# A change to a kernel

A Trainium2 kernel in raw Bass. Each change is traced through the code before it is run; then its result is given, and at the end why.

## The inputs

From the reference program:

~~~python
D_MODEL = 2048
BATCH = 1
SEQ = 256
DEPTH = 1
DEC_BATCH = 8
DEC_SEQ = 4
PAST_LEN = 1024
PAGE_SIZE = 128
MLSTM_HEADS = 8
MLSTM_DH = 128
MLSTM_W = MLSTM_HEADS * MLSTM_DH
MLSTM_CHUNK = 64
MOBA_HEADS = 8
MOBA_DH = 128
MOBA_W = MOBA_HEADS * MOBA_DH
MOBA_BLOCK = 256
MOBA_TOPK = 3
MOBA_QCHUNK = 32
N_MEM = 256
XATTN_HEADS = 4
XATTN_DH = 128
XATTN_W = XATTN_HEADS * XATTN_DH
D_FF = -(-8 * D_MODEL // (3 * 256)) * 256
NORM_EPS = 1e-6
IN_SPLITS = (MLSTM_W, MLSTM_W, MLSTM_W, MLSTM_W, 2 * MLSTM_HEADS, MOBA_W, MOBA_W, MOBA_W, D_MODEL, D_MODEL)
IN_WIDTH = sum(IN_SPLITS)
IN_OFFSETS = tuple(sum(IN_SPLITS[:i + 1]) for i in range(len(IN_SPLITS) - 1))
kernel_name = 'hybrid_mlstm_moba_xattn_decode_step'
~~~

The reference program's inputs, by name, type and shape:

~~~text
x_prompt: float32 [1, 256, 2048]
x_sample: float32 [8, 4, 2048]
cache_k: float32 [1, 80, 128, 8, 128]
cache_v: float32 [1, 80, 128, 8, 128]
cache_mem_k: float32 [1, 8, 256, 4, 128]
cache_mem_v: float32 [1, 8, 256, 4, 128]
state_C: float32 [1, 8, 8, 128, 128]
state_n: float32 [1, 8, 8, 128]
state_m: float32 [1, 8, 8]
page_table: int32 [8, 8]
mem_prompt: float32 [1, 256, 2048]
norm_mix: float32 [1, 2048]
w_in: float32 [1, 2048, 11280]
b_if: float32 [1, 16]
mh_gain: float32 [1, 1024]
w_proj_m: float32 [1, 1024, 2048]
w_proj_a: float32 [1, 1024, 2048]
w_out: float32 [1, 2048, 2048]
norm_xattn: float32 [1, 2048]
norm_mem: float32 [1, 2048]
w_xq: float32 [1, 2048, 512]
w_xk: float32 [1, 2048, 512]
w_xv: float32 [1, 2048, 512]
w_xo: float32 [1, 512, 2048]
norm_ffn: float32 [1, 2048]
w_ffn_gate: float32 [1, 2048, 5632]
w_ffn_up: float32 [1, 2048, 5632]
w_ffn_down: float32 [1, 5632, 2048]
norm_final: float32 [2048]
~~~

## The kernel

This version passes the check below. Parts that the changes do not touch are left out, as marked.

~~~python
import numpy as np
import concourse.bass as bass
from concourse import mybir
from contextlib import ExitStack
F32 = mybir.dt.float32
F32R = mybir.dt.float32r
I32 = mybir.dt.int32
ACT = mybir.ActivationFunctionType
ALU = mybir.AluOpType
AX = mybir.AxisListType.X
ds = bass.ds
P = 128
D = 2048
KT = D // P
TP, NB, TS = 256, 8, 4
NS = NB * TS
NT = TP + NS
H, DH = 8, 128
XH = 4
FF = 5632
PAGES, PAST = 8, 1024
BLOCKS = 4
# ... lines 23 to 28 stand in the diff
W_IF = 4 * H * DH
W_QA = W_IF + 2 * H
W_GM = W_QA + 3 * H * DH
W_GA = W_GM + D
SLOTS = 3
UNIT = KT * 256
# ... lines 35 to 37 left out
def constants():
    at = np.arange(P)
# ... lines 40 to 52 left out
    c["bmask"] = (s[:, None] // TS == np.arange(NB)[None, :]) * 1.0
    c["lastm"] = (s[:, None] == TS * np.arange(NB)[None, :] + TS - 1) * 1.0
    slope = 2.0 ** (-8.0 * np.arange(1, H + 1) / H)
    c["slopes"] = np.repeat(slope[None], P, 0)
    c["rank"] = np.repeat(np.arange(1.0, BLOCKS + 1)[None], P, 0)
    blob = np.zeros((P, CW), np.float32)
    o = 0
# ... lines 60 to 79 stand in the diff
        plan["convs"] += iters * convs
# ... lines 81 to 94 stand in the diff
    def half(self, c):
        return (self.conv0 + c) % 2
    def bank(self, t):
        return (self.tile0 + t) % 2
    def evacs(self, i, t):
        return i * (self.tiles // 2) + (self.tile0 + t) // 2
# ... lines 101 to 103 left out
def hold(eng, sem, value):
    if not (isinstance(value, int) and value <= 0):
        eng.wait_ge(sem, value)
        eng.nop(nofuse=True)
class Chain:
    def __init__(self, eng, sem):
        self.eng, self.sem, self.base, self.k, self.i, self.per = eng, sem, 0, 0, 0, 0
    def loop(self, i, per):
        if isinstance(self.i, int) and self.i == 0 and self.per == 0:
            self.base += self.k
        self.i, self.per, self.k = i, per, 0
    def end(self, n):
        assert self.k == self.per, (self.k, self.per)
        self.base += n * self.per
        self.i, self.per, self.k = 0, 0, 0
    def run(self, ins):
        ins.then_inc(self.sem, 1)
        self.k += 1
    def sync(self):
        self.eng.wait_ge(self.sem, self.i * self.per + (self.base + self.k))
def build(nc, a, o):
    N_PHYS = a["cache_k"].shape[1]
    plan = dict(loads=[0] * SLOTS, reads=[0] * SLOTS, convs=0, tiles=0)
    two = (1, 2)
    p_in = Phase(plan, 1, [(2, 1), (1, 1)], 0, 0)
# ... lines 129 to 138 stand in the diff
    p_mem = Phase(plan, 1, [two] * 4, 8, 8)
    p_xq = Phase(plan, 1, [two] * 2, 4, 4)
    p_xk = Phase(plan, 1, [(1, 1)] * 2, 0, 0)
    p_xv = Phase(plan, 1, [(1, 1)] * 2, 0, 0)
    p_xo = Phase(plan, 1, [two] * 2, 4, 0)
    p_up, p_dn = [], []
    for _ in range(2):
# ... lines 146 to 148 left out
    with ctx:
        arena_at = (nc.sbuf_base + 31) // 32 * 32
        top = [arena_at]
        def at(name, shape, offset, dt=F32):
            return nc.alloc_sbuf_tensor_at(name, shape, dt, offset=offset)
        def put(name, shape, dt=F32):
            off = top[0]
            n = 4 * int(np.prod(shape[1:]))
            top[0] = off + (n + 31) // 32 * 32
            assert top[0] <= nc.sbuf_usable_end, (name, top[0])
            return at(name, shape, off, dt)
        def sem(name):
            return ctx.enter_context(nc.semaphore(name))
        raw = [put(f"raw{s}", [P, UNIT]) for s in range(SLOTS)]
# ... lines 163 to 171 left out
        K = {}
# ... lines 173 to 182 left out
        top[0] = free0
# ... lines 184 to 186 left out
        top[0] = ha0
        htmp = put("m_htmp", [P, 2, NT])
        gT = at("m_gT", [16, NT], ha0)
        arow = at("m_arow", [H, 2, NT], ha0)
# ... lines 191 to 210 left out
        ntA = put("m_ntA", [P, 2, NB])
        top[0] = s0
        qs, ks = put("a_qs", [P, H, NS]), put("a_ks", [P, H, NS])
        Vs = put("a_Vs", [NS, H, P])
        aq, ak, av = [put(f"a_{n}T", [P, 2, NT]) for n in "qkv"]
        pX, pXT = put("a_P", [P, 2, 384]), put("a_PT", [P, 2, 384])
# ... lines 217 to 234 stand in the diff
        ut = put("x_tmp", [P, 2, NT])
        top[0] = s0
        memT = put("c_memT", [P, KT, MEM])
        top[0] = ha0
        mkT, mvT = put("c_mkT", [P, XH, MEM]), put("c_mvT", [P, XH, MEM])
        mKt, mVt = put("c_mKtok", [P, 2, XH * DH]), put("c_mVtok", [P, 2, XH * DH])
        top[0] = s0
# ... lines 242 to 246 left out
        top[0] = free0
        xq = put("c_qT", [P, XH, NT])
        xKT = [put(f"c_KT{n}", [P, 4, P]) for n in range(2)]
        xST, xDP, xPTs = [put(f"c_{n}", [P, 2, P]) for n in ("ST", "Ps", "PTs")]
        top[0] = free0
# ... lines 252 to 254 left out
        B = [ctx.enter_context(nc.psum_tensor(f"bank{b}", [P, 512], F32)) for b in range(8)]
        G = B[0:2]
# ... lines 257 to 259 left out
        def sems(prefix, names):
            return [sem(prefix + n) for n in names.split()]
        const_in, ones_set, params_in, outs = sems("", "const_in ones_set params_in small_outputs_stored")
        landed = [sem(f"raw_landed{s}") for s in range(SLOTS)]
        slot_read = [sem(f"slot_read{s}") for s in range(SLOTS)]
        hi_ready, gemm_done = sems("", "hi_ready gemm_done")
        evac_done = [sem(f"evac_done{b}") for b in range(2)]
        tp_done, tp_even, tp_odd, gains_t, gains_set = sems("", "tp_done tp_even_copied tp_odd_copied gains_transposed gains_set")
        sq_ready, sq_used, ms_ready, ln_ready, r_ready, nt_ready, nh_ready, xn_ready = sems(
            "norm_", "sq_ready sq_used ms_ready ln_ready r_ready tmp_ready hi_ready xn_ready")
        dch, ach, pch = sems("", "dve_order act_order pool_order")
# ... lines 271 to 289 stand in the diff
            "kv_transposed kv_copied kv_stored scores x_ready p_ready p_scaled p_transposed "
            "pt_copied pv s_scores_done s_copied s_rows s_x_ready "
            "s_p_ready s_p_scaled s_p_transposed s_pt_copied s_pv ctx_ready ctx_hi ctx_lo xo_added")
        f_a, f_hi, f_lo = sems("f_", "a_ready hi lo")
        y_r, y_out = sems("y_", "rows_ready stored")
# ... lines 295 to 307 left out
        def _(sp):
            sp.dma_start(blob[:], a["blob"]).then_inc(const_in, 16)
            def load(ph, i, u, dst, src):
                s = ph.slot(u)
                hold(sp, slot_read[s], ph.reads(i, u))
                sp.dma_start(dst, src).then_inc(landed[s], 16)
            def full(ph, u):
                return raw[ph.slot(u)][:].rearrange("p (k c) -> p k c", c=256)
            xp = a["x_prompt"].rearrange("b (t p) d -> (b t) p d", p=P)
            for t in range(2):
                sp.dma_start(raw[0][:, t * D:(t + 1) * D], xp[t]).then_inc(landed[0], 16)
            sp.dma_start(raw[1][0:NS, 0:D], a["x_sample"].rearrange("b t d -> (b t) d")).then_inc(landed[1], 16)
            for n, name in enumerate(("norm_mix", "norm_xattn", "norm_mem", "norm_ffn")):
                sp.dma_start(grow[16 * n:16 * n + 16, :], a[name].rearrange("l (k p) -> (l k) p", p=P)).then_inc(params_in, 16)
            sp.dma_start(grow[64:80, :], a["norm_final"].rearrange("(k p) -> k p", p=P)).then_inc(params_in, 16)
            sp.dma_start(grow[80:88, :], a["mh_gain"].rearrange("l (k p) -> (l k) p", p=P)).then_inc(params_in, 16)
            sp.dma_start(bif[:], a["b_if"].rearrange("l (k a) -> (l k) a", a=1)).then_inc(params_in, 16)
            sp.dma_start(n0raw[:], a["state_n"].rearrange("l b h d -> (l b h) d")).then_inc(params_in, 16)
            sp.dma_start(m0bc[:], a["state_m"].rearrange("l b h -> (l b h)").partition_broadcast(P)).then_inc(params_in, 16)
            sp.wait_ge(m_zero, 1)
            for t in range(TS):
                sp.dma_start(m0tok[t:NS:TS, 2, :], a["state_m"][0]).then_inc(params_in, 16)
# ... lines 330 to 333 left out
            def mo_(i):
                for u, part in enumerate((2, 0, 1)):
                    load(p_mo, i, u, full(p_mo, u), w_in[:, :, ds(i * 256 + (W_QA + part * H * DH), 256)])
            ml(0)
            with sp.Fori(1, 4) as i:
                ml(i)
            with sp.Fori(0, 4) as i:
                mo_(i)
            sp.wait_ge(a_s1, 1)
# ... lines 343 to 361 stand in the diff
            with sp.Fori(0, 8) as i:
                load(p_mx, i, 0, full(p_mx, 0), w_in[:, :, ds(i * 256 + W_GM, 256)])
                load(p_mx, i, 1, full(p_mx, 1), w_in[:, :, ds(i * 256 + W_GA, 256)])
                load(p_mx, i, 2, full(p_mx, 2)[:, 0:8], w_pm[:, :, ds(i * 256, 256)])
                sp.dma_start(full(p_mx, 2)[:, 8:16], w_pa[:, :, ds(i * 256, 256)]).then_inc(landed[p_mx.slot(2)], 16)
            with sp.Fori(0, 4) as i:
# ... lines 368 to 371 left out
            sp.dma_start(raw[0][:, D:2 * D], mp[1]).then_inc(landed[0], 16)
# ... lines 373 to 392 left out
        def _(gp):
# ... lines 394 to 401 left out
            def load_c(i):
                for hh in range(2):
                    gp.dma_start(C0[:, hh, :, :], cs[:, ds(2 * i + hh, 1), :, :].rearrange("k h b v -> k (h b) v")).then_inc(m_c0in, 16)
# ... lines 405 to 440 left out
            for t in range(3):
                gp.wait_ge(tp_even, 9 + 2 * t + 2)
                gp.wait_ge(tp_odd, 8 + 2 * t + 2)
                dst = yp[t] if t < 2 else o["y_sample"].rearrange("b t d -> (b t) d")
# ... lines 445 to 453 left out
        def _(act):
# ... lines 455 to 493 left out
            def ml_evac(i, t):
                u, hh = t // 2, t % 2
                act.wait_ge(gemm_done, p_ml.conv(i, t + 1))
                src = G[p_ml.bank(t)][:, 0:NT]
# ... lines 498 to 502 left out
            def ml_attn(p, j):
                if j == 0:
# ... lines 505 to 507 left out
                    for hh in range(2):
                        nc.scalar.activation(X[:, hh, 0:P], X[:, hh, 0:P], ACT.Exp, bias=ng[:, 0, hh:hh + 1])
                        nc.scalar.activation(X[:, hh, P:384], X[:, hh, P:384], ACT.Exp, bias=ng[:, 1, hh:hh + 1])
                        nc.scalar.activation(X[0:32, hh, 384:416], X[0:32, hh, 384:416], ACT.Exp,
                                             bias=ng[0:32, 2, hh:hh + 1]).then_inc(m_w, 1)
                if j == 1:
# ... lines 514 to 517 left out
                    for hh in range(2):
                        src = tok3(B[7 - hh])
# ... lines 520 to 536 left out
            def ml_body(i, gemm, attn):
                for j in range(8):
# ... lines 539 to 546 left out
                    if gemm and j == 5:
                        act.wait_ge(m_vtr, i + 1)
                        for hh in range(2):
                            src = tok3(B[6 + hh])
# ... lines 551 to 560 left out
            def mo_evac(i, t):
                u, hh = t // 2, t % 2
                act.wait_ge(gemm_done, p_mo.conv(i, t + 1))
                src = G[p_mo.bank(t)]
# ... lines 565 to 568 left out
            def tok_copy(transposed, n, banks, dst, copied):
                act.wait_ge(transposed, n)
                for hh in range(2):
                    src = tok3(banks[hh])
# ... lines 573 to 575 left out
            def mo_attn(p, j):
# ... lines 577 to 588 left out
                if j == 4:
                    act.wait_ge(a_tmp, p + 1)
                    nc.scalar.activation(hah[:, ds(2 * p, 2), 0:TP], atmp[:], ACT.Copy).then_inc(a_hi, 1)
                if j == 5:
                    act.wait_ge(a_ks, 48 * p + 48)
            def mo_body(i, gemm, attn):
                for j in range(6):
                    if gemm:
                        hi(p_mo, i, j // 2, j, src256(p_mo.slot(j // 2), j % 2))
                        if j == 2 and not attn:
                            act.wait_ge(m_c0s, 128)
                            act.wait_ge(m_cps, 64)
# ... lines 601 to 607 left out
                    if gemm and j == 5:
                        wait(act, a_vs, 48 * i)
                        wait(act, a_vcp, i)
                        tok_copy(a_vtr, i + 1, (B[4], B[5]), vst, a_vc)
            mo_body(0, True, False)
# ... lines 613 to 635 stand in the diff
                nc.scalar.activation(sg[:, t, :], G[p_mx.bank(t)][:, 0:NT], ACT.Exp, scale=-1.0).then_inc(evac_done[p_mx.bank(t)], 1)
            def mx_body(i):
                for j in range(6):
                    hi(p_mx, i, j // 2, j, src256(p_mx.slot(j // 2), j % 2))
# ... lines 640 to 646 left out
            for q in range(4):
                a_copy(xh[:, 4 * q:4 * q + 4, :], U[:, 4 * q:4 * q + 4, :]).then_inc(x_uhi, 1)
# ... lines 649 to 651 left out
            for n in (0, 2, 4, 6):
                act.wait_ge(tp_done, 9 + n + 1)
                t, k4 = n // 4, n % 4
                a_copy(memT[:, 4 * k4:4 * k4 + 4, t * P:(t + 1) * P], B[2 + n % 4][:].rearrange("p (k c) -> p k c", c=P)).then_inc(tp_even, 1)
# ... lines 656 to 659 left out
            for j in range(10):
                if j < 8:
                    hi(p_mem, 0, j // 2, j, src256(p_mem.slot(j // 2), j % 2))
                if j >= 2:
                    act.wait_ge(gemm_done, p_mem.conv(0, j - 1))
                    t = j - 2
                    a_copy((mvT, mkT)[t // 4][:, t % 4, :], G[p_mem.bank(t)][:, 0:MEM]).then_inc(evac_done[p_mem.bank(t)], 1)
            for n in range(4):
                act.wait_ge(c_kvt, n + 1)
                a_copy((mVt, mKt)[n // 2][:, n % 2, :], B[2 + n][:]).then_inc(c_kvc, 1)
# ... lines 670 to 731 left out
        def _(dve):
# ... lines 733 to 802 left out
            def c_add(p, hh):
                dve.wait_ge(m_cdec, 2 * p + hh + 1)
                for q in range(2):
                    half = C0[:, hh, 4 * q:4 * q + 4, :].rearrange("p b v -> p (b v)")
# ... lines 807 to 928 left out
            nc.vector.tensor_copy(noutS[:], B[2][0:64, 0:P]).then_inc(m_no, 1)
            nc.vector.tensor_copy(noutP[:], B[2][0:H, P:2 * P]).then_inc(m_no, 1)
            def mo_attn(p, j):
# ... lines 932 to 950 left out
                if j == 4:
# ... lines 952 to 954 left out
                    nc.vector.tensor_tensor(hal[:, pair, 0:TP], atmp[:], hah[:, pair, 0:TP].bitcast(F32), ALU.subtract).then_inc(a_lo, 1)
# ... lines 956 to 965 left out
            dc.loop(3, MO_DVE)
            mo_body(4, False, True)
            dc.end(4)
            def k_copies(kts, tr_sem, ss_sem, mine, base, i):
                for n in range(1, 16, 2):
# ... lines 971 to 1018 stand in the diff
            def mx_tail(i, j):
                dve.wait_ge(x_p, i * 2 + (j + 1))
                dc.run(nc.vector.tensor_tensor(ut[:, 0, :], B[2 + 2 * j][:, 0:NT], sg[:, j, :], ALU.mult))
                dc.run(nc.vector.tensor_tensor(ut[:, 1, :], B[3 + 2 * j][:, 0:NT], sg[:, 2 + j, :], ALU.mult))
                dc.sync()
                nc.vector.tensor_tensor(U[:, ds(i * 2 + j, 1), :], ut[:, 0:1, :], ut[:, 1:2, :], ALU.add).then_inc(x_pe, 2)
                dve.wait_ge(x_pe, 4 * i + (2 * j + 6))
            nc.vector.engine_nop().then_inc(x_pe, 4)
# ... lines 1027 to 1043 left out
            def add_to_x(ph, i, t, conv, m):
                dve.wait_ge(gemm_done, ph.conv(i, conv + 1))
                nc.vector.tensor_tensor(xT[:, m, :], xT[:, m, :], G[ph.bank(t)][:, 0:NT].unsqueeze(1), ALU.add).then_inc(evac_done[ph.bank(t)], 1)
# ... lines 1047 to 1131 left out
            def up_mul(f, i, t):
                dve.wait_ge(gemm_done, p_up[f].conv(i, t + 3))
                nc.vector.tensor_tensor(fa[:, t, :], fg[:, t, :], G[p_up[f].bank(t + 2)][:, 0:NT], ALU.mult).then_inc(f_a, 1)
                nc.vector.engine_nop().then_inc(evac_done[p_up[f].bank(t + 2)], 1)
# ... lines 1136 to 1138 left out
            def up_body(f, i, first):
                for j in range(4):
                    if j < 2 and not first:
                        up_mul(f, i - 1, j)
                    lo(p_up[f], i, j // 2, j, src256(p_up[f].slot(j // 2), j % 2))
                    if j == 3 and not first:
                        up_lo(f, i - 1)
                up_sig(f, i)
                if not first:
# ... lines 1148 to 1154 stand in the diff
                dc.end(FH // 2 - 1)
                up_mul(f, FH // 2 - 1, 0)
                up_mul(f, FH // 2 - 1, 1)
                up_lo(f, FH // 2 - 1)
                ph = p_dn[f]
                def dn_body(i, first):
# ... lines 1161 to 1180 left out
        def _(pe):
            mm = nc.tensor.matmul
            def tile(ph, i, u, c, t, n=NT, reads=1):
                s, half, bank = ph.slot(u), ph.half(c), ph.bank(t)
                pe.wait_ge(slot_read[s], ph.reads(i, u, c % 2 + 1))
# ... lines 1186 to 1196 left out
            def one(out, lhsT, rhs, start=True, stop=True):
                return mm(out, lhsT, rhs, start=start, stop=stop)
            def tr(out, src):
                n = src.shape[0]
                return nc.tensor.transpose(out, src, ident[0:n, 0:n])
# ... lines 1202 to 1324 left out
            pe.wait_ge(m_n, 4)
            pe.wait_ge(m_tmp, 8)
            tr(B[2][0:64, 0:P], nnew[:])
            tr(B[2][0:H, P:2 * P], nP[:]).then_inc(m_nt, 1)
            def mo_attn(p, j):
                if j == 2:
                    pe.wait_ge(evac_done[p_mo.bank(4)], p_mo.evacs(p, 4) + 1)
                    pe.wait_ge(evac_done[p_mo.bank(5)], p_mo.evacs(p, 5) + 1)
                    pe.wait_ge(m_no, 2)
# ... lines 1334 to 1352 left out
                if j == 5:
                    pe.wait_ge(a_kc, p + 1)
# ... lines 1355 to 1362 left out
                        pe.wait_ge(evac_done[p_mo.bank(0)], p_mo.evacs(i, 0) + 1)
                        pe.wait_ge(evac_done[p_mo.bank(1)], p_mo.evacs(i, 1) + 1)
                        rows((B[4], B[5]), av, 0).then_inc(a_vtr, 1)
            mo_body(0, True, False)
# ... lines 1367 to 1438 stand in the diff
                    tile(p_mx, i, j // 2, j, j)
                for j in range(2):
                    c = 4 + j
                    half = p_mx.half(c)
                    pe.wait_ge(slot_read[p_mx.slot(2)], p_mx.reads(i, 2, j + 1))
# ... lines 1444 to 1451 left out
                    pe.drain().then_inc(x_p, 1)
# ... lines 1453 to 1456 left out
            pe.wait_ge(landed[0], p_min.landed(0, 0))
# ... lines 1458 to 1465 left out
            pe.drain().then_inc(slot_read[0], 1)
# ... lines 1467 to 1495 left out
            for h in range(XH):
                for m in range(2):
                    last = one(B[6 + h // 2][:, (h % 2) * TP:(h % 2 + 1) * TP], mVt[:, m, h * P:(h + 1) * P], xPT[:, h, m * MEM:(m + 1) * MEM],
                               start=m == 0, stop=m == 1)
                if h % 2:
                    last.then_inc(c_pv, 1)
            pe.wait_ge(c_ctx, 2)
# ... lines 1503 to 1514 stand in the diff
            tr(B[2][:, P:2 * P], xST[:, 1, :]).then_inc(c_rows, 1)
            pe.wait_ge(c_spn, 1)
            tr(B[2][:, 0:P], xDP[:, 0, :])
            tr(B[2][:, P:2 * P], xDP[:, 1, :]).then_inc(c_spt, 1)
            pe.wait_ge(c_spc, 1)
            for u in range(2):
                s = p_xv.slot(u)
                pe.wait_ge(landed[s], p_xv.landed(0, u))
# ... lines 1523 to 1529 left out
                last.then_inc(slot_read[s], 1)
            pe.drain().then_inc(c_spv, 1)
            pe.wait_ge(c_clo, 1)
            for c in range(4):
                half = p_xo.half(c)
                pe.wait_ge(slot_read[p_xo.slot(c // 2)], p_xo.reads(0, c // 2, c % 2 + 1))
# ... lines 1536 to 1538 left out
                for m in range(4):
                    out = B[4 * (c % 2) + m][:, 0:NT]
                    for k in range(XH):
                        cols = slice(m * P, (m + 1) * P)
# ... lines 1543 to 1549 left out
            for f in range(2):
# ... lines 1551 to 1557 left out
                with pe.Fori(0, 8) as i:
                    for j in range(4):
                        u, t, half = j // 2, j % 2, ph.half(j)
# ... lines 1561 to 1587 left out
def kernel(**inputs):
# ... lines 1589 to 1592 left out
    blob, dec = constants()
# ... lines 1594 to 1602 left out
~~~

## The check

Each version is built for the chip and then run in the instruction-level simulator with its race detector on. The run must end, and the outputs must be finite and agree with the reference within bounds. A version can fail by a data race, a semaphore race, a deadlock, NaN or inf, wrong values, a read of memory that it has not written, or a refusal by the build. The simulator fills memory that was never written with NaN and refuses most reads of bytes that still belong to an earlier tile.

## Change 1, to the kernel above

~~~diff
--- before.py
+++ after.py
@@ -23,6 +23,7 @@
 MEM = 256
 FH = FF // P // 2
 FU = FH // 2
+OWN = NS - TS
 NEG = -1e30
 EPS = 1e-6
 SCALE = float(DH) ** -0.5
@@ -60,20 +61,21 @@
     for name, w in CONST.items():
         blob[:c[name].shape[0], o:o + w] = c[name]
         o += w
-    b4, h, t = at // 32, at // 4 % 8, at % 4
-    dec = np.zeros((P, PAST + 2 * NS), np.float32)
+    r = np.arange(NS)
+    h, t = r // TS, r % TS
+    dec = np.full((NS, PAST + OWN + NS), NEG, np.float32)
     dec[:, :PAST] = -slope[h][:, None] * (PAST + t[:, None] - np.arange(PAST)[None])
-    for g in range(2):
-        ok = (s[None] // TS == 4 * g + b4[:, None]) & (s[None] % TS <= t[:, None])
-        dec[:, PAST + g * NS:PAST + (g + 1) * NS] = np.where(ok, -slope[h][:, None] * (t[:, None] - s[None] % TS), NEG)
+    own = np.arange(TS)[None]
+    dec[:, PAST + OWN:PAST + NS] = np.where(own <= t[:, None], -slope[h][:, None] * (t[:, None] - own), NEG)
     return blob, dec
 class Phase:
-    def __init__(self, plan, iters, units, convs, tiles):
+    def __init__(self, plan, iters, units, convs, tiles, slots=range(10 ** 3)):
         self.loads0, self.reads0 = list(plan["loads"]), list(plan["reads"])
         self.conv0, self.tile0 = plan["convs"], plan["tiles"]
         self.units, self.convs, self.tiles, self.iters = units, convs, tiles, iters
-        self.loads_per = [16 * sum(d for u, (d, r) in enumerate(units) if u % SLOTS == s) for s in range(SLOTS)]
-        self.reads_per = [sum(r for u, (d, r) in enumerate(units) if u % SLOTS == s) for s in range(SLOTS)]
+        self.slots = [s % SLOTS for s in slots[:len(units)]]
+        self.loads_per = [16 * sum(d for u, (d, r) in enumerate(units) if self.slots[u] == s) for s in range(SLOTS)]
+        self.reads_per = [sum(r for u, (d, r) in enumerate(units) if self.slots[u] == s) for s in range(SLOTS)]
         for s in range(SLOTS):
             plan["loads"][s] += iters * self.loads_per[s]
             plan["reads"][s] += iters * self.reads_per[s]
@@ -81,14 +83,14 @@
         plan["tiles"] += iters * tiles
         assert iters == 1 or (convs % 2 == 0 and tiles % 2 == 0)
     def slot(self, u):
-        return u % SLOTS
+        return self.slots[u]
     def landed(self, i, u):
-        s = u % SLOTS
-        mine = 16 * sum(d for v, (d, r) in enumerate(self.units) if v % SLOTS == s and v <= u)
+        s = self.slots[u]
+        mine = 16 * sum(d for v, (d, r) in enumerate(self.units) if self.slots[v] == s and v <= u)
         return i * self.loads_per[s] + (self.loads0[s] + mine)
     def reads(self, i, u, n=0):
-        s = u % SLOTS
-        mine = sum(r for v, (d, r) in enumerate(self.units) if v % SLOTS == s and v < u)
+        s = self.slots[u]
+        mine = sum(r for v, (d, r) in enumerate(self.units) if self.slots[v] == s and v < u)
         return i * self.reads_per[s] + (self.reads0[s] + mine + n)
     def conv(self, i, c):
         return i * self.convs + (self.conv0 + c)
@@ -129,10 +131,9 @@
     p_gate = Phase(plan, 1, [(1, 1)], 1, 1)
     p_ml = Phase(plan, 4, [two] * 4, 8, 8)
     p_mo = Phase(plan, 4, [two] * 3, 6, 6)
-    p_dk, p_dv = [], []
-    for _ in range(2):
-        p_dk.append(Phase(plan, 4, [(4, 1)] * 2, 0, 0))
-        p_dv.append(Phase(plan, 4, [(4, 1)] * 2, 0, 0))
+    p_d0 = Phase(plan, 1, [(4, 1)] * 2, 0, 0)
+    p_d = Phase(plan, NB - 1, [(4, 1)] * 4, 0, 0, (0, 1, 0, 2))
+    p_d8 = Phase(plan, 1, [(4, 1)] * 2, 0, 0, (0, 2))
     p_mx = Phase(plan, 8, [two, two, (2, 2)], 6, 4)
     p_wo = Phase(plan, 4, [two] * 2, 4, 4)
     p_min = Phase(plan, 1, [(2, 1)], 0, 0)
@@ -217,18 +218,19 @@
         kst, vst = put("a_kst", [P, 3, 2, P]), put("a_vst", [P, 3, 2, P])
         arm, asum = put("a_max", [P, 2, 2]), put("a_sum", [P, 2, 2])
         atmp = put("a_tmp", [P, 2, TP])
-        dtab = put("d_table", [P, PAST + 2 * NS])
+        dtab = put("d_table", [NS, PAST + OWN + NS])
         ptab = put("d_pages", [1, NB * PAGES], I32)
         moba_end = top[0]
         top[0] = s0 + 4 * (2 * H * NS + H * P)
-        ST, STo = put("d_ST", [P, PAGES, P]), put("d_STown", [NS, P])
         KTb = [put(f"d_KT{n}", [P, 4, P]) for n in range(2)]
         hsd = put("d_h", [P, H, NS])
-        gs, geq, pen = put("d_gate", [P, BLOCKS]), put("d_eq", [P, BLOCKS]), put("d_pen", [P, BLOCKS])
-        dmn, dmx, dsum = put("d_min", [P, 1]), put("d_max", [P, 1]), put("d_sum", [P, 1])
-        DP = put("d_P", [P, PAST + NS])
-        PT = put("d_PT", [P, PAGES + 1, P])
-        assert top[0] <= moba_end - 4 * (PAST + 2 * NS) - 4 * NB * PAGES
+        qpad = put("d_qpad", [P, H * (NS + TS)])
+        gs, geq, pen = put("d_gate", [NS, BLOCKS]), put("d_eq", [NS, BLOCKS]), put("d_pen", [NS, BLOCKS])
+        dmn, dmx, dsum = put("d_min", [NS, 1]), put("d_max", [NS, 1]), put("d_sum", [NS, 1])
+        DP = put("d_P", [NS, PAST + NS])
+        PT = put("d_PT", [P, PAGES + 1, NS])
+        hrow = put("d_hrow", [NS, H * P])
+        assert top[0] <= moba_end - 4 * (PAST + OWN + NS) - 4 * NB * PAGES
         top[0] = s0
         U = put("x_u", [P, KT, NT])
         sg = put("x_gates", [P, 4, NT])
@@ -271,19 +273,19 @@
         g_t, g_tok, g_abs, g_lf, g_cum, g_a, g_aT, g_aTs = sems(
             "gate_", "transposed tokens softplus lf cumsum a aT aT_copied")
         (m_mem, m_zero, m_arow, m_s1, m_g, m_em, m_w, m_qc, m_ktr, m_kc, m_gl, m_gls, m_we, m_sw, m_s2, m_swt, m_tq, m_kw,
-         m_vx, m_s3, m_s3b, m_hs, m_sq, m_ms, m_sc, m_hsr, m_s4, m_tmp, m_hi, m_lo, m_cadd, m_cp, m_cdec, m_c0in, m_c0s,
-         m_cps, m_vtr, m_vc, m_so, m_n, m_nt, m_no) = sems("m_", "buffers_set m0_zeroed arow scores g_ready em_ready "
+         m_vx, m_s3, m_hs, m_sq, m_ms, m_sc, m_hsr, m_s4, m_tmp, m_hi, m_lo, m_cadd, m_cp, m_cdec, m_c0in, m_c0s,
+         m_cps, m_vtr, m_vc, m_n, m_nt, m_no) = sems("m_", "buffers_set m0_zeroed arow scores g_ready em_ready "
             "w_ready qc_copied k_transposed k_copied glast_psum glast_exponents wend_ready sw_ready sw_transposed swt_copied "
-            "tq_ready kw_ready vexp_ready numerators c_sample_h1 numerators_copied squares meansq rstd h_scaled "
+            "tq_ready kw_ready vexp_ready numerators numerators_copied squares meansq rstd h_scaled "
             "h_transposed tmp_ready h_hi h_lo c_added cp_ready c_decayed c_in c_stored cp_stored v_transposed v_copied "
-            "o_ready n_ready n_transposed n_out_ready")
+            "n_ready n_transposed n_out_ready")
         (a_s1, a_x, a_p, a_pn, a_ptr, a_ptc, a_pv, a_tmp, a_hi, a_lo, a_ktr, a_kc, a_vtr, a_vc, a_ks, a_vs, a_vcp) = sems(
             "a_", "scores x_ready p_ready p_scaled p_transposed pt_copied pv tmp_ready h_hi h_lo k_transposed k_copied "
             "v_transposed v_copied k_stored v_stored v_sample_copied")
-        (d_tab, d_pg, d_tr, d_ss, d_kta, d_ktd, d_sc, d_st, d_own, d_rows, d_sm, d_p, d_pn, d_ptr, d_ptc, d_pv, d_h,
-         d_hi, d_lo) = sems("d_", "table_in pages_in k_transposed scores_done k_copied_even k_copied_odd scores_of_batch "
-            "scores_copied own_scores rows_transposed exponents_ready p_ready p_scaled p_transposed pt_copied pv "
-            "h_ready h_hi h_lo")
+        (d_tab, d_pg, d_q, d_tr, d_ss, d_kta, d_ktd, d_sc, d_sm, d_p, d_pn, d_ptr, d_ptc, d_pva, d_pvb, d_va, d_vb, d_ht, d_h,
+         d_hi, d_lo) = sems("d_", "table_in pages_in q_ready k_transposed scores_done k_copied_even k_copied_odd scores_of_batch "
+            "exponents_ready p_ready p_scaled p_transposed pt_copied pv_first_heads pv_last_heads "
+            "h_rows_first h_rows_last h_transposed h_ready h_hi h_lo")
         x_p, x_pe, x_uhi, x_ulo = sems("x_", "products products_read u_hi u_lo")
         (c_kvt, c_kvc, c_out, c_s, c_x, c_p, c_pn, c_ptr, c_ptc, c_pv,
          c_sc, c_st, c_rows, c_sx, c_sp, c_spn, c_spt, c_spc, c_spv, c_ctx, c_chi, c_clo, c_xo) = sems("c_",
@@ -343,19 +345,22 @@
             sp.dma_start(dtab[:], a["dec"]).then_inc(d_tab, 16)
             sp.dma_start(ptab[:], a["page_table"].rearrange("b n -> (b n)").unsqueeze(0)).then_inc(d_pg, 16)
             sp.wait_ge(d_pg, 16)
-            def pages(ph, i, g, cache):
+            def pages(ph, i, u, b, first, cache):
+                s = ph.slot(u)
+                hold(sp, slot_read[s], ph.reads(i, u))
+                for n in range(4):
+                    page = sp.value_load(ptab[0:1, ds(b * PAGES + (first + n), 1)], min_val=0, max_val=N_PHYS - 1)
+                    sp.dma_start(raw[s][:, n * H * DH:(n + 1) * H * DH],
+                                 cache[0, ds(page, 1)].rearrange("a t h d -> (a t) (h d)")).then_inc(landed[s], 16)
+            for u in range(2):
+                pages(p_d0, 0, u, 0, 4 * u, a["cache_k"])
+            with sp.Fori(1, NB) as b:
                 for u in range(2):
-                    s = ph.slot(u)
-                    hold(sp, slot_read[s], ph.reads(i, u))
-                    for n in range(4):
-                        page = sp.value_load(ptab[0:1, ds(i * PAGES + (4 * g * PAGES + 4 * u + n), 1)], min_val=0, max_val=N_PHYS - 1)
-                        sp.dma_start(raw[s][:, n * H * DH:(n + 1) * H * DH],
-                                     cache[0, ds(page, 1)].rearrange("a t h d -> (a t) (h d)")).then_inc(landed[s], 16)
-            for g_ in range(2):
-                with sp.Fori(0, 4) as i:
-                    pages(p_dk[g_], i, g_, a["cache_k"])
-                with sp.Fori(0, 4) as i:
-                    pages(p_dv[g_], i, g_, a["cache_v"])
+                    pages(p_d, b - 1, u, b, 4 * u, a["cache_k"])
+                for u in range(2):
+                    pages(p_d, b - 1, 2 + u, b - 1, 4 * u, a["cache_v"])
+            for u in range(2):
+                pages(p_d8, 0, u, NB - 1, 4 * u, a["cache_v"])
             def wt(name):
                 return a[name].rearrange("l (t p) n -> p (l t) n", p=P)
             w_pm, w_pa, w_out = wt("w_proj_m"), wt("w_proj_a"), wt("w_out")
@@ -613,23 +618,34 @@
             with act.Fori(1, 4) as i:
                 mo_body(i, True, True)
             mo_body(4, False, True)
-            def k_copies(kts, tr_sem, ss_sem, mine, base, i, parity, copy):
+            def k_copies(kts, tr_sem, ss_sem, mine, base, i, parity, copy, between=None):
                 for n in range(parity, 16, 2):
                     act.wait_ge(tr_sem, i * 16 + (base + n + 1))
                     act.wait_ge(ss_sem, i * 16 + (base + n + 1))
                     copy(kts[n % 2][:], B[2 + n % 4][:].rearrange("p (h c) -> p h c", c=P)).then_inc(mine, 1)
+                    if n == 4 and between:
+                        between()
             def a_copy(dst, src):
                 return nc.scalar.activation(dst, src, ACT.Copy)
-            for g_ in range(2):
-                with act.Fori(0, 4) as i:
-                    k_copies(KTb, d_tr, d_ss, d_kta, 64 * g_, i, 0, a_copy)
-                act.wait_ge(d_sm, g_ + 1)
-                nc.scalar.activation(DP[:], DP[:], ACT.Exp, bias=dmx[:], accum_out=dsum[:]).then_inc(d_p, 1)
-                act.wait_ge(d_ptr, g_ + 1)
-                for q in range(2):
-                    a_copy(PT[:, 4 * q:4 * q + 4, :], B[2 + q][:].rearrange("p (n c) -> p n c", c=P))
-                a_copy(PT[0:NS, 8, :], B[4][0:NS, 0:P]).then_inc(d_ptc, 1)
-            act.wait_ge(d_h, 8)
+            def d_batch(b, k, v):
+                def pt_copy():
+                    act.wait_ge(d_ptr, b)
+                    a_copy(PT[:, 0:PAGES, :], B[0][:, 0:PAGES * NS].rearrange("p (n c) -> p n c", c=NS))
+                    a_copy(PT[0:NS, PAGES, :], B[0][0:NS, PAGES * NS:(PAGES + 1) * NS]).then_inc(d_ptc, 1)
+                if k:
+                    k_copies(KTb, d_tr, d_ss, d_kta, 0, b, 0, a_copy, pt_copy if v else None)
+                    act.wait_ge(d_sm, b + 1)
+                    nc.scalar.activation(DP[:], DP[:], ACT.Exp, bias=dmx[:], accum_out=dsum[:]).then_inc(d_p, 1)
+                else:
+                    pt_copy()
+                if v:
+                    act.wait_ge(d_pva, b)
+                    a_copy(hrow[:, 0:4 * P], B[2][0:NS, :]).then_inc(d_va, 1)
+            d_batch(0, True, False)
+            with act.Fori(1, NB) as b:
+                d_batch(b, True, True)
+            d_batch(NB, False, True)
+            act.wait_ge(d_h, NB + 1)
             a_copy(hah[:, :, TP:NT], hsd[:]).then_inc(d_hi, 1)
             def mx_evac(i, t):
                 act.wait_ge(gemm_done, p_mx.conv(i, t + 1))
@@ -971,48 +987,57 @@
                     dve.wait_ge(tr_sem, i * 16 + (base + n + 1))
                     dve.wait_ge(ss_sem, i * 16 + (base + n + 1))
                     nc.vector.tensor_copy(kts[1][:], B[2 + n % 4][:].rearrange("p (h c) -> p h c", c=P)).then_inc(mine, 1)
-            for g_ in range(2):
-                with dve.Fori(0, 4) as i:
-                    k_copies(KTb, d_tr, d_ss, d_ktd, 64 * g_, i)
-                    dve.wait_ge(d_sc, i + (4 * g_ + 1))
-                    nc.vector.tensor_copy(ST[:, :, ds(i * 32, 32)], B[6][:, 0:256].rearrange("p (n c) -> p n c", c=32)).then_inc(d_st, 1)
-                dve.wait_ge(d_own, g_ + 1)
-                nc.vector.tensor_copy(STo[:], B[7][0:NS, 0:P]).then_inc(d_st, 1)
-                dve.wait_ge(d_rows, g_ + 1)
-                for q in range(2):
-                    dc.run(nc.vector.reduce_sum(gs[:, 2 * q:2 * q + 2], B[2 + q][:].rearrange("p (n c) -> p n c", c=256), AX))
-                dc.sync()
-                dc.run(nc.vector.tensor_reduce(dmn[:], gs[:], AX, ALU.min))
-                dc.sync()
-                dc.run(nc.vector.tensor_scalar(geq[:], gs[:], dmn[:], None, ALU.is_equal))
-                dc.sync()
-                dc.run(nc.vector.tensor_tensor(geq[:], geq[:], K["rank"], ALU.mult))
-                dc.sync()
-                dc.run(nc.vector.reduce_max(dmx[:], geq[:], AX))
-                dc.sync()
-                dc.run(nc.vector.tensor_scalar(pen[:], geq[:], dmx[:], NEG, ALU.is_equal, ALU.mult))
-                dc.sync()
-                dve.wait_ge(d_tab, 16)
-                for n in range(BLOCKS):
-                    dc.run(nc.vector.scalar_tensor_tensor(DP[:, n * 256:(n + 1) * 256], B[2 + n // 2][:, (n % 2) * 256:(n % 2) * 256 + 256],
-                                                          pen[:, n:n + 1], dtab[:, n * 256:(n + 1) * 256], ALU.add, ALU.add))
-                dc.run(nc.vector.tensor_tensor(DP[:, PAST:], B[4][:, 0:NS], dtab[:, PAST + g_ * NS:PAST + (g_ + 1) * NS], ALU.add))
-                dc.sync()
-                dc.run(nc.vector.reduce_max(dmx[:], DP[:], AX))
-                dc.sync()
-                nc.vector.tensor_scalar(dmx[:], dmx[:], -1.0, None, ALU.mult).then_inc(d_sm, 1)
-                dve.wait_ge(d_p, g_ + 1)
-                dc.run(nc.vector.reciprocal(dsum[:], dsum[:]))
-                dc.sync()
-                nc.vector.tensor_scalar(DP[:], DP[:], dsum[:], None, ALU.mult).then_inc(d_pn, 1)
-                with dve.Fori(0, 4) as i:
-                    dc.loop(i, 1)
-                    dve.wait_ge(d_pv, i + (4 * g_ + 1))
-                    dst = hsd[:, :, ds(i * TS + g_ * 16, TS)]
-                    dc.run(nc.vector.tensor_copy(dst, B[5][:, 0:32].rearrange("p (h t) -> p h t", t=TS)))
-                    dc.sync()
-                    nc.vector.tensor_tensor(dst, dst, B[6][:, 0:32].rearrange("p (h t) -> p h t", t=TS), ALU.add).then_inc(d_h, 1)
-                dc.end(4)
+            def d_batch(b, k, v):
+                if k:
+                    nc.vector.tensor_copy(qpad[:].rearrange("p (h c) -> p h c", c=NS + TS)[:, :, 0:TS],
+                                          qs[:, :, ds(b * TS, TS)]).then_inc(d_q, 1)
+                    k_copies(KTb, d_tr, d_ss, d_ktd, 0, b)
+                    dve.wait_ge(d_sc, b + 1)
+                    for q in range(2):
+                        dc.run(nc.vector.reduce_sum(gs[:, 2 * q:2 * q + 2], B[6 + q][0:NS, :].rearrange("p (n c) -> p n c", c=256), AX))
+                    dc.sync()
+                    dc.run(nc.vector.tensor_reduce(dmn[:], gs[:], AX, ALU.min))
+                    dc.sync()
+                    dc.run(nc.vector.scalar_tensor_tensor(geq[:], gs[:], dmn[:], K["rank"][0:NS], ALU.is_equal, ALU.mult))
+                    dc.sync()
+                    dc.run(nc.vector.reduce_max(dmx[:], geq[:], AX))
+                    dc.sync()
+                    dc.run(nc.vector.tensor_scalar(pen[:], geq[:], dmx[:], NEG, ALU.is_equal, ALU.mult))
+                    dc.sync()
+                    for n in range(BLOCKS):
+                        dc.run(nc.vector.scalar_tensor_tensor(DP[:, n * 256:(n + 1) * 256], B[6 + n // 2][0:NS, (n % 2) * 256:(n % 2) * 256 + 256],
+                                                              pen[:, n:n + 1], dtab[:, n * 256:(n + 1) * 256], ALU.add, ALU.add))
+                    dc.run(nc.vector.tensor_tensor(DP[:, PAST:], B[1][0:NS, 256:256 + NS], dtab[:, ds(b * -TS + (PAST + OWN), NS)], ALU.add))
+                    dc.sync()
+                    dc.run(nc.vector.reduce_max(dmx[:], DP[:], AX))
+                    dc.sync()
+                    nc.vector.tensor_scalar(dmx[:], dmx[:], -1.0, None, ALU.mult).then_inc(d_sm, 1)
+                    dve.wait_ge(d_p, b + 1)
+                    dc.run(nc.vector.reciprocal(dsum[:], dsum[:]))
+                    dc.sync()
+                    nc.vector.tensor_scalar(DP[:], DP[:], dsum[:], None, ALU.mult).then_inc(d_pn, 1)
+                if v:
+                    dve.wait_ge(d_pvb, b)
+                    nc.vector.tensor_copy(hrow[:, 4 * P:], B[3][0:NS, :]).then_inc(d_vb, 1)
+                    dve.wait_ge(d_ht, b)
+                    nc.vector.tensor_copy(hsd[:, :, ds(b * TS - TS, TS)],
+                                          B[1][:, 0:H * (NS + TS)].rearrange("p (h c) -> p h c", c=NS + TS)[:, :, 0:TS]).then_inc(d_h, 1)
+            dve.wait_ge(a_kc, 4)
+            dve.wait_ge(a_ks, 16 * 12)
+            dve.wait_ge(a_vs, 16 * 12)
+            dve.wait_ge(a_vcp, 4)
+            dve.wait_ge(a_lo, 4)
+            dve.wait_ge(d_tab, 16)
+            dc.run(nc.vector.memset(qpad[:], 0.0))
+            dc.sync()
+            nc.vector.engine_nop().then_inc(d_h, 1)
+            d_batch(0, True, False)
+            D_DVE = 13
+            with dve.Fori(1, NB) as b:
+                dc.loop(b - 1, D_DVE)
+                d_batch(b, True, True)
+            dc.end(NB - 1)
+            d_batch(NB, False, True)
             dve.wait_ge(d_hi, 1)
             nc.vector.tensor_tensor(hal[:, :, TP:NT], hsd[:], hah[:, :, TP:NT].bitcast(F32), ALU.subtract).then_inc(d_lo, 1)
             dve.wait_ge(d_lo, 1)
@@ -1148,7 +1173,6 @@
                     dve.wait_ge(f_lo, i + f * (FH // 2))
             for f in range(2):
                 up_body(f, 0, True)
-                n0 = dc.k
                 with dve.Fori(1, FH // 2) as i:
                     dc.loop(i - 1, 3)
                     up_body(f, i, False)
@@ -1367,72 +1391,80 @@
             with pe.Fori(1, 4) as i:
                 mo_body(i, True, True)
             mo_body(4, False, True)
-            def k_scores(ph, i, kts, tr_sem, ss_sem, even, odd, base, src, q, out, slot_of, units):
+            def k_scores(ph, i, count, kts, base, src, score, between=None):
                 for n in range(17):
+                    if n == 4 and between:
+                        between()
                     if n < 16:
-                        if n % (16 // units) == 0:
-                            u = n // (16 // units)
-                            pe.wait_ge(landed[ph.slot(u)], ph.landed(i, u))
+                        if n % 8 == 0:
+                            pe.wait_ge(landed[ph.slot(n // 8)], ph.landed(i, n // 8))
                         for m in range(4):
                             last = tr(B[2 + n % 4][:, m * P:(m + 1) * P], src(n, m))
-                        last.then_inc(tr_sem, 1)
+                        last.then_inc(d_tr, 1)
                     if n:
-                        pe.wait_ge((even, odd)[(n - 1) % 2], i * 8 + (base // 2 + (n - 1) // 2 + 1))
+                        pe.wait_ge((d_kta, d_ktd)[(n - 1) % 2], count * 8 + (base // 2 + (n - 1) // 2 + 1))
                         for m in range(4):
-                            last = one(out(n - 1, m), kts[(n - 1) % 2][:, m, :], q(n - 1, m))
-                            if m == 0 and n % (16 // units) == 0:
-                                last.then_inc(slot_read[ph.slot(slot_of(n - 1))], 1)
-                        last.then_inc(ss_sem, 1)
+                            last = score(n - 1, m, kts[(n - 1) % 2][:, m, :])
+                            if m == 0 and n % 8 == 0:
+                                last.then_inc(slot_read[ph.slot((n - 1) // 8)], 1)
+                        last.then_inc(d_ss, 1)
             pe.wait_ge(d_tab, 16)
             pe.wait_ge(a_vcp, 4)
             pe.wait_ge(evac_done[p_mo.bank(5)], p_mo.evacs(3, 5) + 1)
             pe.wait_ge(a_kc, 4)
             pe.drain().then_inc(d_ss, 2)
-            for g_ in range(2):
-                ph = p_dk[g_]
-                with pe.Fori(0, 4) as i:
+            def d_batch(b, k, v):
+                def pt():
+                    hold(pe, d_pn, b)
+                    for n in range(PAGES):
+                        tr(B[0][:, n * NS:(n + 1) * NS], DP[:, n * P:(n + 1) * P])
+                    tr(B[0][0:NS, PAGES * NS:(PAGES + 1) * NS], DP[:, PAST:PAST + NS]).then_inc(d_ptr, 1)
+                if k:
+                    ph, i = (p_d, b - 1) if v else (p_d0, 0)
                     def src(n, m):
-                        page, half = n // 2, n % 2
-                        c = (page % 4) * H * DH + (4 * half + m) * DH
-                        return raw[ph.slot(page // 4)][:, c:c + DH]
-                    def q(n, m):
-                        return qs[:, 4 * (n % 2) + m, ds(i * TS + g_ * 16, TS)]
-                    def out(n, m):
-                        c = (n // 2) * 32 + (4 * (n % 2) + m) * TS
-                        return B[6][:, c:c + TS]
-                    k_scores(ph, i, KTb, d_tr, d_ss, d_kta, d_ktd, 64 * g_, src, q, out, lambda n: n // 8, 2)
-                    pe.drain().then_inc(d_sc, 1)
-                    pe.wait_ge(d_st, i + (5 * g_ + 1))
-                own = B[7][0:NS, 0:P].rearrange("p (b h t) -> p h b t", h=H, t=TS)
-                for h in range(H):
-                    last = one(own[:, h], ks[:, h, :], qs[:, h, 16 * g_:16 * g_ + 16].rearrange("p (b t) -> p b t", t=TS))
-                last.then_inc(d_own, 1)
-                pe.wait_ge(d_st, 5 * g_ + 5)
-                for n in range(PAGES):
-                    tr(B[2 + n // 4][:, (n % 4) * P:(n % 4 + 1) * P], ST[:, n, :])
-                tr(B[4][:, 0:NS], STo[:]).then_inc(d_rows, 1)
-                pe.wait_ge(d_pn, g_ + 1)
-                for n in range(PAGES):
-                    tr(B[2 + n // 4][:, (n % 4) * P:(n % 4 + 1) * P], DP[:, n * P:(n + 1) * P])
-                tr(B[4][0:NS, 0:P], DP[:, PAST:PAST + NS]).then_inc(d_ptr, 1)
-                pe.wait_ge(d_ptc, g_ + 1)
-                ph = p_dv[g_]
-                with pe.Fori(0, 4) as i:
+                        c = (n // 2 % 4) * H * DH + (4 * (n % 2) + m) * DH
+                        return raw[ph.slot(n // 8)][:, c:c + DH]
+                    def score(n, m, kt):
+                        page, h = n // 2, 4 * (n % 2) + m
+                        return one(B[6 + page // 4][0:NS, (page % 4) * P:(page % 4 + 1) * P], qpad[:, h * NS:(h + 1) * NS], kt,
+                                   start=h == 0, stop=h == H - 1)
+                    pe.wait_ge(d_q, b + 1)
+                    if v:
+                        pe.wait_ge(d_sm, b)
+                    k_scores(ph, i, b, KTb, 0, src, score, pt if v else None)
+                    pe.wait_ge(d_h, b if v else 1)
+                    for h in range(H):
+                        last = one(B[1][0:NS, 256:256 + NS], qpad[:, h * NS:(h + 1) * NS], ks[:, h, :], start=h == 0, stop=h == H - 1)
+                    last.then_inc(d_sc, 1)
+                else:
+                    pt()
+                if v:
+                    ph, i, u0 = (p_d, b - 1, 2) if k else (p_d8, 0, 0)
+                    pe.wait_ge(d_ptc, b)
                     for u in range(2):
-                        s = ph.slot(u)
-                        pe.wait_ge(landed[s], ph.landed(i, u))
-                        for h in range(H):
-                            cols = ds(i * 32 + h * TS, TS)
-                            dst = B[5 + u][:, h * TS:(h + 1) * TS]
+                        s = ph.slot(u0 + u)
+                        pe.wait_ge(landed[s], ph.landed(i, u0 + u))
+                        for half in range(2):
+                            out = B[2 + half][0:NS, :]
                             for n in range(4):
-                                c = n * H * DH + h * DH
-                                last = one(dst, raw[s][:, c:c + DH], PT[:, 4 * u + n, cols], start=n == 0, stop=n == 3 and u == 0)
-                                if h == H - 1 and n == 3:
-                                    last.then_inc(slot_read[s], 1)
-                            if u == 1:
-                                last = one(dst, Vs[:, h, :], PT[0:NS, PAGES, cols], start=False)
-                    last.then_inc(d_pv, 1)
-                    pe.wait_ge(d_h, i + (4 * g_ + 1))
+                                c = n * H * DH + half * 512
+                                last = one(out, PT[:, 4 * u + n, :], raw[s][:, c:c + 512], start=u == 0 and n == 0, stop=False)
+                            if half:
+                                last.then_inc(slot_read[s], 1)
+                            if u:
+                                last = one(out, PT[0:NS, PAGES, :], Vs[:, 4 * half:4 * half + 4, :].rearrange("p h d -> p (h d)"), start=False)
+                                last.then_inc((d_pva, d_pvb)[half], 1)
+                    if k:
+                        pe.wait_ge(d_sm, b + 1)
+                    for half in range(2):
+                        hold(pe, (d_va, d_vb)[half], b)
+                        for h in range(4 * half, 4 * half + 4):
+                            last = tr(B[1][:, h * NS:(h + 1) * NS], hrow[:, h * P:(h + 1) * P])
+                    last.then_inc(d_ht, 1)
+            d_batch(0, True, False)
+            with pe.Fori(1, NB) as b:
+                d_batch(b, True, True)
+            d_batch(NB, False, True)
             pe.wait_ge(d_lo, 1)
             with pe.Fori(0, 8) as i:
                 for j in range(4):
@@ -1503,12 +1535,10 @@
             def xsrc(n, m):
                 c = (n % 8) * XH * DH + m * DH
                 return raw[p_xk.slot(n // 8)][:, c:c + DH]
-            def xqs(n, m):
-                return xq[:, m, TP + TS * (n // 2):TP + TS * (n // 2) + TS]
-            def xout(n, m):
+            def xscore(n, m, kt):
                 c = (n % 2) * P + (n // 2) * 16 + m * TS
-                return B[6][:, c:c + TS]
-            k_scores(p_xk, 0, xKT, d_tr, d_ss, d_kta, d_ktd, 128, xsrc, xqs, xout, lambda n: n // 8, 2)
+                return one(B[6][:, c:c + TS], kt, xq[:, m, TP + TS * (n // 2):TP + TS * (n // 2) + TS])
+            k_scores(p_xk, 0, 0, xKT, 128, xsrc, xscore)
             pe.drain().then_inc(c_sc, 1)
             pe.wait_ge(c_st, 1)
             tr(B[2][:, 0:P], xST[:, 0, :])
~~~

### Trace

1. Hunks in order.
- `OWN = 28`.
- `dec` becomes `[32, 1084]`, filled with NEG, with the own block at columns 1052:1056. `Phase` gains `slots`.
- New phases: `p_d0` (slots 0,1), `p_d` (0,1,0,2; 7 trips), `p_d8` (0,2).
- Buffers: `dtab` resized, `qpad [128,288]` and `hrow [32,1024]` new, `DP` and `PT` smaller.
- Semaphores: `m_s3b`, `m_so`, `d_st`, `d_own`, `d_rows`, `d_pv` are removed; `d_q`, `d_pva`, `d_pvb`, `d_va`, `d_vb`, `d_ht` are added.
- SP, ACT and DVE: per-batch `pages` and `d_batch`.
- `n0` is removed.
- PE: `k_scores` takes `score` and `between`; `d_batch` uses B0, B1, B2, B3, B6, B7, and B2 to B5 through `k_scores`.
- `xscore` replaces `xqs` and `xout`.

2. Names and counts. The `m_` list drops two variables and two strings. The `d_` list has 21 variables and 21 strings. `dc.run` with k true: 2+1+1+1+1+4+1+1+1 = 13 = `D_DVE`; the v part has none. `range(1000)[:n]` slices legally. The semaphore total is unchanged (six out, six in). Any use of `m_s3b`, `m_so` or `n0` would stand in lines left out.

3. Raw slots. Per `p_d` trip, slot 0 takes K pages 0-3 and then V pages 0-3, slot 1 takes K 4-7, and slot 2 takes V 4-7. Reads per trip are 2, 1, 1. PE increments slot 0 at n=8, slot 1 at n=16, and each V slot under `if half:`. The V load into slot 0 holds on `reads(i,2)` = base+1, which is the n=8 score; that matmul follows all slot-0 transposes, and the Trainium skill's PSUM page states that matmuls complete in program order. Slot 0's next load waits for the read, so `landed` is unambiguous. No cycle forms: the K 4-7 load is issued before the V hold.

4. Layout. `qpad` head h sits at column 36h. The lhsT window `h*32:(h+1)*32` holds it at offset 4h, so row r = 4h+t, matching `h, t = r // TS, r % TS`. Head 7 occupies 252:256, inside 224:256. For h≥1 the previous head ends at 36h−32 ≤ 32h, outside the window. The own table starts at 1052−4b, which puts the own block at offset 4b; b=7 starts at 1024 and b=0 ends at 1084. The read from B1 at 36h+t equals transpose h (column 32h) plus row 4h+t; the largest column is 255. The indices agree.

5. Score accumulation. Each page of B6/B7 opens with `start=h == 0`, and its 8 heads finish (n=2p, 2p+1) before the next page starts. The cleared bits leave earlier data in place. The PV groups in B2 and B3 each start once at u=0, n=0, and no transpose falls between. Both accumulate correctly.

6. `qpad` rewrite. DVE's copy for b+1 follows `wait_ge(d_sc, b + 1)`, incremented by the last matmul that reads `qpad`. The memset is synced by `dc.sync()` and follows the `a_*` waits. Closed by `d_sc`.

7. B6, B7 and B1 own scores. PE's scores of batch b wait `d_sm` ≥ b, which DVE raises after a `dc.sync()` covering the `DP` builds of b−1. The `hrow` transposes into B1 wait `d_sm` ≥ b+1. The own matmuls wait `d_h`: `engine_nop` gives 1 and batch b's v part raises it to b+1, so before batch 2 the wait for 2 covers batch 1's B1 read. The final value is 9 = `NB + 1`, as ACT expects.

8. B0, `PT`, `DP`. `pt()` in batch b holds `d_pn` ≥ b; the previous ACT read of B0 was covered by `pe.wait_ge(d_ptc, b−1)`. ACT's `PT` write waits `d_ptr` ≥ b, a PE increment after the previous PV matmuls. DVE overwrites `DP` after `d_sc` ≥ b+1, later than `pt()` on PE. `pt_copy` after ACT's n=4 needs `d_ptr`, issued at PE's n=4, before transpose 4; no cycle.

9. B2/B3 between K transposes and PV. PV starts after the scores for n=14 and n=15, which waited on `d_kta`/`d_ktd` counts 8b+8; all K copies are complete. The next batch's transposes into B2 and B3 follow `hold(pe, d_va, b)` and `hold(pe, d_vb, b)`. In batch 8, no K transposes precede PV. `d_ss` starts at 2; copy n waits 16b+n+1, meaning score n−2 done, which guards `KTb`. After 8 batches the count is 128+2, matching base 128 of the cross-attention call.

10. `hrow` writes. ACT writes `hrow[:, 0:512]` after `d_pva` ≥ b and DVE the rest after `d_pvb` ≥ b; both increments follow the previous transposes on PE. ACT reads B2 while PE may still write B3, a different bank. Ordered.

11. Is `dsum` or `dmx` overwritten early? ACT's Exp for b+1 waits `d_sm` ≥ b+2, which depends on `d_sc` ≥ b+2, after PE held `d_pn` ≥ b+1 in `pt()`. So the `DP` scale reading `dsum` is complete. DVE's `reduce_max(dmx)` for b+1 follows `wait_ge(d_p, b + 1)`. DVE's write of `DP` for b+1 against its own scale of b is ordered by the same chain through `d_pn` and `d_sc`.

12. Batch 8 on PE skips `d_h`. Its transposes write `B[1][:, 0:256]`; DVE's read of B1 in batch 7 precedes `d_h` = 8. PE holds `d_va` ≥ 8 before half 0, and `d_vb` ≥ 8 only before half 1. Does anything order half 0's transposes after DVE's batch-7 read? In trips with k true, `d_h` ≥ b and `d_sm` ≥ b+1 do so. In batch 8, `if k:` skips both. PE's waits there are:
- `d_pn` ≥ 8, raised in DVE's batch 7 before its v part;
- `d_ptc` ≥ 8 and `d_va` ≥ 8, from ACT, whose batch-8 waits are `d_ptr` and `d_pva` only;
- `landed`, from SP, which depends on `slot_read` only.

DVE's `tensor_copy(hsd..., B[1]...)` of batch 7 comes after `wait_ge(d_ht, 7)` and reads columns 36h..36h+3 for h=0..7. PE's batch-8 half-0 transposes write columns 0:128, which include 0, 36, 72 and 108. The first wait that reaches past that copy is `d_vb` ≥ 8, placed after these four transposes. ACT first waits on `d_h` after batch 8. The write and the read are unordered, in the same bank and the same bytes. The Trainium skill's PSUM page states that two engines on one bank and quadrant collide.

13. Remaining places. The first B0 write is in batch 1 and the first B1 write follows `evac_done[p_mo.bank(5)]`; the other bank's evacuation is covered by PE's wait on `evac_done[p_mo.bank(4)]` in `mo_attn`. `p_mx` writes B0/B1 after `d_lo`, behind `d_h` = 9. The union area changes from ST 4096 + STo 512 + DP 4224 + PT 4608 to qpad 1152 + DP 4224 + PT 1152 + hrow 4096 bytes, so it shrinks; `dtab` shrinks by 16 bytes.

14. Weighing. Counts, layout and liveness close, and no build fault shows in the printed lines. The one open fault is step 12: batch 8's first four transposes into B1 have no semaphore path from DVE's batch-7 read of B1. In time the read would usually finish first, but the missing order holds on every schedule. The forecast is a data race on PSUM bank 1 in the tail batch.

Verdict before the run: it fails with a data race (chance of passing: 14 in 100).

### Result

The version failed with a data race.

~~~text
PsumBankConflict: PSUM bank conflict (core 0): PE WRITE(bank1) and the earlier DVE READ(bank1) both use PSUM bank 1, partitions 0-31, and nothing orders them: the earlier instruction is DVE instruction #650 and engine PE is only synchronized with DVE instructions through #649.
Prior Instruction I-3285 : DVE TensorCopy out=[dt.float32@d_h_139_set:R[DVE_tmp_3290][[256, 128], [32, 8], [1, 4]]] in=[dt.float32@bank1_set:[[512, 128], [36, 8], [1, 4]]]  update:S[d_h_ready]++1
Current Instruction I-6575 :  PE Matmult out=[dt.float32@bank1_set:[[512, 128], [1, 32]]] in=[dt.float32@consts_59_set:[[1276, 32], [1, 32]], dt.float32@d_hrow_149_set:[[1024, 32], [1, 128]]] start_tensor_calc=True stop_tensor_calc=True is_transpose=True tile_size=(32, 128) tile_position=(0, 0) 
  Fil
~~~

## Trying a fix

Step 12 found it: DVE's #650, batch 7's stride-36 read of bank1 that raises `d_h_ready`, against batch 8's PE transpose I-6575, PE being synchronized only through #649. The tail call needs `d_h` ≥ 8 before half 0, which the skipped `if k:` waits supply elsewhere.

~~~diff
--- before.py
+++ after.py
@@ -1457,4 +1457,6 @@
                     if k:
                         pe.wait_ge(d_sm, b + 1)
+                    else:
+                        pe.wait_ge(d_h, b)
                     for half in range(2):
                         hold(pe, (d_va, d_vb)[half], b)
~~~

`engine_nop` and batches 1 to 7 bring `d_h` to 8, so the tail's wait covers the batch-7 copy out of B1. That copy needs only `d_ht` ≥ 7, already raised, so no cycle forms; the ninth increment follows `d_ht` ≥ 8 and thus the wait. No count or space changes. What remains is a fault after this point that the stop hid, in the tail or the phases after it; the printed waits there appear complete. Chance of passing: 86 in 100.

The patched version passed the check.

The run confirms that the tail's missing `d_h` wait was the fault; the patched version was not run on a chip. The patch cures it and gives up only the overlap of the tail's first four transposes with that copy. "That copy needs only `d_ht` ≥ 7" is false: in DVE's order it also follows the waits for `d_p` ≥ 8 and `d_pvb` ≥ 7. Neither depends on the new wait.

## Why change 1 failed

Two engines that use one PSUM bank and the same partitions need an order between them, as the message says; the Trainium skill's PSUM page agrees, per bank and quadrant. Before the change PE waited `pe.wait_ge(d_h, i + (4 * g_ + 1))` after every batch, the last included. On a chip an overlap would raise a collision error and give the reader wrong data, by that page. Whether the two overlap in time is not run.

The trace in hindsight. Step 12 decided it, with the right pair and cause. Step 7's "The `hrow` transposes into B1 wait `d_sm` ≥ b+1" is false for the tail, where `if k:` skips that wait.

Step 13 has the banks crossed: "the first B1 write follows `evac_done[p_mo.bank(5)]`" offers that wait as B1's guard. `tile0` is 1 + 32 = 33, so `p_mo.bank(5)` is (33 + 5) % 2 = 0. The wait guards B0, and B1 is "the other bank".

Step 2 (uses of `m_s3b`, `m_so`, `n0`) rested on left-out lines. The patched version differs from the failing one only by the `d_h` wait and passes, which settles for the simulator that no such use is left and that the first B1 write is ordered; it does not show by which wait. Step 14's "would usually finish first" is a guess, not run. The trace named no second fault.

To carry over. When a batch loop is software-pipelined with flags for its first and last trips, list the waits that each flag skips. Then check in the peeled trips that each access still has an ordering path from every earlier conflicting access by another engine. In PSUM two engines conflict when they use the same bank and quadrant, whichever columns they touch.
